# A change to a kernel

A Trainium2 kernel in Tile for eight cores. Each change is traced through the code before it is run; then its result is given, and at the end why.

## The inputs

From the reference program:

~~~python
D_MODEL = 1024
BATCH = 1
SEQ = 512
DEPTH = 1
N_HEADS = 8
HEAD_DIM = 64
ATTN_WIDTH = N_HEADS * HEAD_DIM
MOBA_BLOCK = 256
MOBA_TOPK = 3
MOBA_Q_CHUNK = 64
POOL_WINDOWS = (2, 4, 8, 16)
POOL_GROUPS = len(POOL_WINDOWS)
POOL_WIDTH = D_MODEL // 2
POOL_GROUP_WIDTH = POOL_WIDTH // POOL_GROUPS
N_BRANCHES = 2
IN_WIDTH = 3 * ATTN_WIDTH + POOL_WIDTH + N_BRANCHES * D_MODEL
REL_BUCKETS = 32
REL_MAX_DIST = 128
N_EXPERT_GROUPS = 4
EXPERTS_PER_GROUP = 8
N_EXPERTS = N_EXPERT_GROUPS * EXPERTS_PER_GROUP
EXPERT_TOPK = 2
D_EXPERT = D_MODEL // 2
N_MOD = 6
EPS = 1e-6
NEG_INF = -1e30
kernel_name = "hybrid_moba_pool_hmoe_adaln_block"
_drawn_inputs = setup_float32
def setup_float32(seed: int = 0) -> dict:
    key = jax.random.key(0)
    ks = jax.random.split(key, 22)
    f32 = jnp.float32
    D = D_MODEL
    PGW = POOL_GROUP_WIDTH
    def nrm(k, shape, s):
        return jax.random.normal(k, shape, f32) * s
    return {
        "x": nrm(ks[0], (BATCH, SEQ, D), 1.0),
        "c": nrm(ks[1], (BATCH, D), 1.0),
        "w_ada": nrm(ks[2], (DEPTH, D, N_MOD * D), 0.5 * D ** -0.5),
        "b_ada": nrm(ks[3], (DEPTH, N_MOD * D), 0.02),
        "norm1_g": 1.0 + nrm(ks[4], (DEPTH, D), 0.05),
        "w_in": nrm(ks[5], (DEPTH, D, IN_WIDTH), D ** -0.5),
        "b_gate": nrm(ks[6], (DEPTH, N_BRANCHES * D), 0.02),
        "rel_bias": nrm(ks[7], (REL_BUCKETS, N_HEADS), 0.5),
        "pool_w": nrm(ks[8], (DEPTH, POOL_GROUPS, PGW, PGW), PGW ** -0.5),
        "pool_scale": 1.0 + nrm(ks[9], (DEPTH, POOL_WIDTH), 0.1),
        "w_branch_attn": nrm(ks[10], (DEPTH, ATTN_WIDTH, D), ATTN_WIDTH ** -0.5),
        "w_branch_pool": nrm(ks[11], (DEPTH, POOL_WIDTH, D), POOL_WIDTH ** -0.5),
        "w_out": nrm(ks[12], (DEPTH, D, D), D ** -0.5),
        "norm2_g": 1.0 + nrm(ks[13], (DEPTH, D), 0.05),
        "w_router_group": nrm(ks[14], (DEPTH, D, N_EXPERT_GROUPS), D ** -0.5),
        "b_router_group": nrm(ks[15], (DEPTH, N_EXPERT_GROUPS), 0.01),
        "w_router_expert": nrm(ks[16], (DEPTH, D, N_EXPERTS), D ** -0.5),
        "b_router_expert": nrm(ks[17], (DEPTH, N_EXPERTS), 0.01),
        "w_expert_gate": nrm(ks[18], (DEPTH, N_EXPERTS, D, D_EXPERT), D ** -0.5),
        "w_expert_up": nrm(ks[19], (DEPTH, N_EXPERTS, D, D_EXPERT), D ** -0.5),
        "w_expert_down": nrm(ks[20], (DEPTH, N_EXPERTS, D_EXPERT, D), D_EXPERT ** -0.5),
        "norm_f_g": 1.0 + nrm(ks[21], (D,), 0.05),
    }
def setup_float32(seed=0):
    import zlib
    import numpy as np
    out = dict(_drawn_inputs(seed))
    spreads = {}
    factors = {'b_ada': 3.203,
     'norm1_g': 4.895,
     'b_gate': 8.0,
     'rel_bias': 4.289,
     'pool_scale': 3.345,
     'norm2_g': 3.212,
     'b_router_group': 26.183,
     'b_router_expert': 8.0}
    for name, (base, spread) in spreads.items():
        noise = np.random.default_rng([zlib.crc32(name.encode()), seed]).standard_normal(out[name].shape)
        drawn = base * np.exp(spread * noise) if base else spread * noise
        out[name] = jnp.asarray(drawn.astype(out[name].dtype))
    for name, factor in factors.items():
        out[name] = (out[name] * factor).astype(out[name].dtype)
    return out
def setup_inputs():
    return {k: jnp.asarray(v).astype(jnp.bfloat16) for k, v in setup_float32(0).items()}
~~~

## The kernel

This version passes the check below.

~~~python
import math
import numpy as np
import concourse.bass as bass
from concourse import mybir
DT = mybir.dt
F32, BF, FH = DT.float32, DT.bfloat16, DT.float16
AF = mybir.ActivationFunctionType
ALU = mybir.AluOpType
AX = mybir.AxisListType
GRP = [list(range(8))]
C = 64
def input_shard_spec():
    e = (None, ("core_a", "core_b", "hbm"), None, None)
    return {"w_expert_gate": e, "w_expert_up": e, "w_expert_down": e}
def _bucket(n):
    n = np.maximum(n, 0)
    nf = np.maximum(n, 1).astype(np.float32)
    large = 16 + (np.log(nf / np.float32(16)) / np.float32(math.log(8.0)) * np.float32(16)).astype(np.int32)
    return np.where(n < 16, n, np.minimum(large, 31))
def _consts():
    c = {}
    oh = np.zeros((32, 512), np.float32)
    m = np.arange(512)
    oh[_bucket(511 - m), m] = 1.0
    c["onehot"] = oh
    band = np.zeros((8, 128, 288), np.float32)
    sl, tl = np.arange(128)[:, None], np.arange(144)[None, :]
    for r in range(8):
        w = (2, 4, 8, 16)[r // 2]
        inw = ((tl >= sl) & (tl - sl < w)).astype(np.float32)
        eye = (tl == sl).astype(np.float32)
        band[r, :, 0:144] = inw / np.minimum(tl + 1, w) - eye
        band[r, :, 144:288] = inw / w - eye
    c["band"] = band
    return c
def kernel(tc, ins, outs):
    nc = tc.nc
    out = outs[0]
    V, A, G, PE, SP = nc.vector, nc.scalar, nc.gpsimd, nc.tensor, nc.sync
    pid = nc.partition_id()
    import ml_dtypes
    cs = _consts()
    dr = {"onehot": nc.inline_tensor(cs["onehot"].astype(ml_dtypes.bfloat16), name="c_onehot")}
    dr["band"] = nc.inline_tensor(cs["band"].reshape(1024, 288).astype(np.float16), name="c_band")
    rsc = nc.dram_tensor("rsc", [640], BF)
    from contextlib import ExitStack
    st = ExitStack()
    with st:
        st.enter_context(tc.manual_schedule())
        cpool = st.enter_context(tc.sbuf_pool(name="cpool", bufs=1))
        xpool = st.enter_context(tc.sbuf_pool(name="xpool", bufs=1))
        psp = st.enter_context(tc.psum_pool(name="psp", bufs=8))
        def ps(dt=F32, tag="ps"):
            return psp.tile([128, 512 if dt == F32 else 1024], dt, name=tag, tag=tag, bufs={"ps": 5, "s": 3}[tag])
        def ct(shape, dt, name, pool=None):
            return (pool or cpool).tile(shape, dt, name=name)
        def open_cc(outs_, n):
            es = ExitStack()
            cc = es.enter_context(tc.collective(replica_groups=GRP, shared_outs=[o[:] for o in outs_], sems=n))
            return es, cc
        def send(cc, j, dst, src, pat, form="rearrange", **kw):
            inc = cc.remote_dma_broadcast_einops(dst[:], src[:], remote_sem=cc.sems[j], **{form: pat}, **kw)
            cc.wait_inc(cc.sems[j], inc, acquire=[dst[:]])
        e1 = ExitStack()
        wp = st.enter_context(tc.sbuf_pool(name="wp", bufs=1))
        early = e1.enter_context(tc.sbuf_pool(name="early", bufs=1))
        SYNC = mybir.DependencyInfo(mybir.DependencyClass.Sync, mybir.DependencyReason.DATA)
        chain, named = [], []
        def after(inst, on):
            tc.add_manual_dep(inst.ins, on.ins.name, SYNC, reason="load order")
        def big(dst, src, depth=3):
            i = SP.dma_start(out=dst, in_=src)
            chain.append(i)
            if len(chain) > depth:
                after(i, chain[-1 - depth])
            named.append(i)
            return i
        def pieces(dst, src, n, q, depth=3):
            w = n // q
            for h in range(q):
                big(dst[:, w * h:w * h + w], src[:, w * h:w * h + w], depth)
        def row128(ap):
            return ap.rearrange("(a b) -> a b", b=128)
        adaA = early.tile([128, 8, 256], BF, name="adaA", tag="ap")
        adav = ins["w_ada"][0, :, bass.ds(pid * 256, 256)].rearrange("(k p) n -> p k n", p=128)
        for h in range(2):
            SP.dma_start(out=adaA[:, 4 * h:4 * h + 4], in_=adav[:, 4 * h:4 * h + 4])
        crow = early.tile([8, 128], BF, name="crow")
        A.dma_start(out=crow[:], in_=row128(ins["c"][0]))
        rows = early.tile([128, 128], BF, name="rows")
        V.memset(rows[:], 0.0)
        A.dma_start(out=rows[8:56, :], in_=row128(ins["b_ada"][0]))
        A.dma_start(out=rows[56:64, :], in_=row128(ins["norm1_g"][0]))
        onehot = early.tile([32, 512], BF, name="onehot")
        A.dma_start(out=onehot[:], in_=dr["onehot"][:, :])
        relb = early.tile([32, 1], BF, name="relb")
        SP.dma_start(out=relb[:], in_=ins["rel_bias"][:, bass.ds(pid, 1)])
        x_sb = early.tile([128, 4, 1024], BF, name="x_sb", tag="xw")
        xv = ins["x"][0].rearrange("(t p) f -> p t f", p=128)
        pieces(x_sb, xv, 4, 2)
        one1 = early.tile([1, 8], F32, name="one1")
        V.memset(one1[:], 0.0)
        A.activation(one1[:], one1[:], AF.Tanh)
        wqk = early.tile([128, 8, 4, 64], BF, name="wqk")
        wv = ins["w_in"][0].rearrange("(k p) (w n) -> p k w n", p=128, w=8)
        for w in range(4):
            chain.append(SP.dma_start(out=wqk[:, :, w, :], in_=wv[:, :, w, bass.ds(pid * 64, 64)]))
        wz = early.tile([128, 8, 256], BF, name="wz")
        adaB = wp.tile([128, 8, 512], BF, name="adaB", tag="adaB")
        def loads1a():
            for b in range(2):
                big(wz[:, :, 128 * b:128 * b + 128], ins["w_in"][0, :, 2048 + 1024 * b:3072 + 1024 * b][:, bass.ds(pid * 128, 128)].rearrange("(k p) n -> p k n", p=128))
        def loads1b():
            av = ins["w_ada"][0, :, 2048:6144][:, bass.ds(pid * 512, 512)].rearrange("(k p) n -> p k n", p=128)
            for h in range(2):
                big(adaB[:, 4 * h:4 * h + 4], av[:, 4 * h:4 * h + 4])
        wr = ct([128, 8, 36], BF, "wr")
        brow = ct([64, 36], BF, "brow")
        pwb = wp.tile([64, 8, 128], BF, name="pwb")
        wbp = wp.tile([128, 4, 128], BF, name="wbp")
        wba = wp.tile([128, 4, 128], BF, name="wba")
        wo = wp.tile([128, 8, 1024], BF, name="wo")
        band = early.tile([128, 2, 144], FH, name="band")
        rowb = early.tile([128, 128], BF, name="rowb")
        G.memset(rowb[:], 0.0)
        def loads2():
            SP.dma_start(out=band[:], in_=dr["band"][bass.ds(pid * 128, 128), :].rearrange("p (a b) -> p a b", a=2))
            SP.dma_start(out=rowb[64:72, :], in_=row128(ins["norm2_g"][0]))
            SP.dma_start(out=rowb[72:80, :], in_=row128(ins["norm_f_g"]))
            SP.dma_start(out=rowb[80:84, :], in_=row128(ins["pool_scale"][0]))
            for b in range(2):
                SP.dma_start(out=rowb[84 + b:85 + b, :], in_=ins["b_gate"][0:1, 1024 * b:1024 * b + 1024][:, bass.ds(pid * 128, 128)])
            SP.dma_start(out=pwb[:], in_=ins["pool_w"][0].rearrange("g (h p) n -> p (g h) n", p=64))
            big(wbp[:], ins["w_branch_pool"][0, :, bass.ds(pid * 128, 128)].rearrange("(g q) n -> q g n", q=128))
            big(wba[:], ins["w_branch_attn"][0, :, bass.ds(pid * 128, 128)].rearrange("(q t) n -> q t n", t=4))
            SP.dma_start(out=wr[:, :, 0:4], in_=ins["w_router_group"][0].rearrange("(k p) n -> p k n", p=128))
            SP.dma_start(out=wr[:, :, 4:36], in_=ins["w_router_expert"][0].rearrange("(k p) n -> p k n", p=128))
            SP.dma_start(out=brow[:, 0:4], in_=ins["b_router_group"][0:1, :].broadcast_to([64, 4]))
            SP.dma_start(out=brow[:, 4:36], in_=ins["b_router_expert"][0:1, :].broadcast_to([64, 32]))
            pieces(wo, ins["w_out"][0].rearrange("(k q) n -> q k n", q=128), 8, 8, 4)
        EW = {}
        def load_gu(e, pool):
            g = pool.tile([128, 8, 512], BF, name="eg%d" % e)
            u = pool.tile([128, 8, 512], BF, name="eu%d" % e)
            d = pool.tile([128, 4, 1024], BF, name="ed%d" % e)
            pieces(g, ins["w_expert_gate"][0, e].rearrange("(k p) n -> p k n", p=128), 8, 4, 4)
            pieces(u, ins["w_expert_up"][0, e].rearrange("(k p) n -> p k n", p=128), 8, 4, 4)
            EW[e] = (g, u, d)
        def load_down(e, h):
            hs = slice(512 * h, 512 * h + 512)
            pieces(EW[e][2][:, :, hs], ins["w_expert_down"][0, e].rearrange("(k p) n -> p k n", p=128)[:, :, hs], 4, 2, 4)
        mAg = ct([128, 8, 2], F32, "mAg")
        esA, ccA = open_cc([mAg], 1)
        onesb = ct([128, 128], BF, "onesb")
        G.memset(onesb[:], 1.0)
        ident = ct([128, 128], BF, "ident")
        G.affine_select(ident[:], onesb[:], pattern=[[-1, 128]], compare_op=ALU.is_equal, fill=0.0, base=0, channel_multiplier=1)
        flip = early.tile([128, 128], BF, name="flip")
        G.affine_select(flip[:], onesb[:], pattern=[[1, 128]], compare_op=ALU.is_equal, fill=0.0, base=-127, channel_multiplier=1)
        epsc = ct([128, 1], F32, "epsc")
        G.memset(epsc[:], 1e-6)
        nh = ct([128, 4], F32, "nh")
        G.memset(nh[:], -0.5)
        onesf = ct([128, 128], F32, "onesf")
        G.memset(onesf[:], 1.0)
        identf = ct([128, 128], F32, "identf")
        G.tensor_copy(identf[:], ident[:])
        identh = ct([128, 128], FH, "identh")
        G.tensor_copy(identh[:], ident[:])
        qcol = early.tile([128, 1], F32, name="qcol")
        G.memset(qcol[0:64, :], 0.125)
        G.memset(qcol[64:128, :], 1.0)
        wrm = ct([128, 512], BF, "wrm")
        G.memset(wrm[:], 0.0)
        def warm(n):
            w = ps()
            for i in range(n):
                PE.matmul(w[:], lhsT=wrm[:, 0:128], rhs=wrm[:], start=True, stop=True)
        cp_ = ps(BF)
        PE.transpose(cp_[:, 0:8], crow[:], ident[0:8, 0:8])
        cth = early.tile([128, 8], F32, name="cth")
        A.activation(cth[:], cp_[:, 0:8], AF.Tanh, scale=0.5)
        V.tensor_scalar(cth[:], cth[:], 0.5, 0.5, op0=ALU.mult, op1=ALU.add)
        ca = early.tile([128, 8], F32, name="ca")
        V.tensor_tensor(ca[:], cth[:], cp_[:, 0:8], op=ALU.mult)
        ch = early.tile([128, 8, 2], BF, name="ch")
        V.tensor_copy(ch[:, :, 0], ca[:])
        V.tensor_tensor(ch[:, :, 1], ca[:], ch[:, :, 0], op=ALU.subtract)
        def ada(wt, n, name):
            p = ps()
            first = True
            for k in range(8):
                for j in range(n):
                    PE.matmul(p[:, 2 * j:2 * j + 2], lhsT=wt(k)[:, 128 * j:128 * j + 128], rhs=ch[:, k, :], start=first, stop=(k == 7 and j == n - 1), skip_group_check=True)
                    first = False
            m = early.tile([128, n], F32, name=name)
            V.tensor_reduce(m[:], p[:, 0:2 * n].rearrange("p (n t) -> p n t", t=2), axis=AX.X, op=ALU.add)
            return m
        mA = ada(lambda k: adaA[:, k], 2, "mA")
        send(ccA, 0, mAg, mA, "R p f -> S p R f", form="repeat")
        esA.close()
        mBg = ct([128, 8, 4], F32, "mBg")
        dG = wp.tile([64, 8, 512], FH, name="dG")
        oG = wp.tile([128, 4, 512], FH, name="oG")
        mx_ = wp.tile([128, 16, 64], FH, name="mx_")
        xT = early.tile([128, 8, 512], BF, name="xT")
        ss = early.tile([128, 4], F32, name="ss")
        sqj = early.tile([128, 1024], BF, name="sqj", tag="sw")
        def xt(h, kh):
            tp = ps(BF)
            for kk in range(4):
                for t in range(2):
                    PE.transpose(tp[:, kk * 256 + t * 128:kk * 256 + t * 128 + 128], x_sb[:, 2 * h + t, (4 * kh + kk) * 128:(4 * kh + kk) * 128 + 128], ident[:])
            V.tensor_copy(xT[:, 4 * kh:4 * kh + 4, 256 * h:256 * h + 256], tp[:].rearrange("p (a b) -> p a b", a=4))
        def sqa(t):
            A.activation(sqj[:], x_sb[:, t, :], AF.Square, accum_out=ss[:, t:t + 1])
        rs = early.tile([128, 4], F32, name="rs")
        dgs = []
        def rms(t0_, t1_):
            G.tensor_scalar(ss[:, t0_:t1_], ss[:, t0_:t1_], 1.0 / 1024, 1e-6, op0=ALU.mult, op1=ALU.add)
            G.tensor_tensor(rs[:, t0_:t1_], ss[:, t0_:t1_], nh[:, t0_:t1_], op=ALU.pow)
            for t in range(t0_, t1_):
                dg = early.tile([128, 128], F32, name="dg%d" % t, tag="dg", bufs=4)
                G.tensor_scalar(dg[:], identf[:], rs[:, t:t + 1], None, op0=ALU.mult)
                dgs.append(dg)
        rp = ps()
        PE.matmul(rp[0:1, 0:512], lhsT=relb[:], rhs=onehot[:], start=True, stop=True)
        rrow = early.tile([1, 640], BF, name="rrow")
        G.memset(rrow[:], -1e30)
        V.tensor_copy(rrow[:, 0:512], rp[0:1, 0:512])
        xt(0, 0)
        sqa(0)
        xt(0, 1)
        sqa(1)
        rms(0, 2)
        vtp = ps(BF)
        PE.transpose(vtp[:, 0:128], rows[:], ident[:])
        xt(1, 0)
        vt = ct([128, 128], F32, "vt")
        V.tensor_copy(vt[:], vtp[:, 0:128])
        xt(1, 1)
        sqa(2)
        sqa(3)
        rms(2, 4)
        tb = early.tile([128, 512], BF, name="tb")
        SP.dma_start(out=rsc[:].rearrange("(a b) -> a b", a=1), in_=rrow[:])
        loads1a()
        SP.dma_start(out=tb[:], in_=bass.AP(rsc, 0, [[1, 128], [1, 512]]))
        loads1b()
        loads2()
        n0 = len(named)
        for e in range(3):
            load_gu(e, xpool)
        modA = ct([128, 16], F32, "modA")
        V.tensor_tensor(modA[:], mAg[:].rearrange("p r n -> p (r n)"), vt[:, 8:24], op=ALU.add)
        a1 = ct([128, 8], F32, "a1")
        V.scalar_tensor_tensor(a1[:], modA[:, 8:16], 1.0, vt[:, 56:64], op0=ALU.add, op1=ALU.mult)
        sh = early.tile([128, 8, 2], BF, name="sh")
        V.tensor_copy(sh[:, :, 0], modA[:, 0:8])
        V.tensor_tensor(sh[:, :, 1], modA[:, 0:8], sh[:, :, 0], op=ALU.subtract)
        warm(6)
        wh = early.tile([128, 8, 512], FH, name="wh", tag="xw")
        wl = early.tile([128, 8, 256], FH, name="wl", tag="sw")
        for k in range(8):
            wk = wqk[:, k].rearrange("p a b -> p (a b)")
            A.activation(wh[:, k, 0:256], wk, AF.Copy, scale=a1[:, k:k + 1])
            V.scalar_tensor_tensor(wl[:, k, :], wk, a1[:, k:k + 1], wh[:, k, 0:256], op0=ALU.mult, op1=ALU.subtract)
        for k in range(8):
            G.tensor_scalar(wh[:, k, 256:512], wz[:, k, :], a1[:, k:k + 1], None, op0=ALU.mult)
        bc = early.tile([128, 4], F32, name="bc")
        def biases(b0):
            bp = ps()
            first = True
            for b in (b0, b0 + 1):
                for k in range(8):
                    w = wqk[:, k].rearrange("p a b -> p (a b)")[:, 128 * b:128 * b + 128] if b < 2 else wz[:, k, 128 * b - 256:128 * b - 128]
                    PE.matmul(bp[:, 2 * b:2 * b + 2], lhsT=w, rhs=sh[:, k, :], start=first, stop=(b != b0 and k == 7), skip_group_check=True)
                    first = False
            V.tensor_reduce(bc[:, b0:b0 + 2], bp[:, 2 * b0:2 * b0 + 4].rearrange("p (n t) -> p n t", t=2), axis=AX.X, op=ALU.add)
        biases(0)
        V.tensor_tensor(bc[:, 0:1], bc[:, 0:1], qcol[:], op=ALU.mult)
        rbq = early.tile([128, 512], F32, name="rbq")
        rbc = early.tile([128, 512], F32, name="rbc")
        def proj_mm(p, b, two, k0=0, k1=8):
            for k in range(k0, k1):
                for w in ((wh, wl) if two else (wh,)):
                    PE.matmul(p[:], lhsT=w[:, k, 128 * b:128 * b + 128], rhs=xT[:, k, :], start=(k == 0 and w is wh), stop=(k == 7 and w is ((wh, wl) if two else (wh,))[-1]))
        def proj_ev(p, b):
            t = early.tile([128, 512], F32, name="t%d" % b, tag="t", bufs=2)
            V.tensor_tensor(t[:], p[:], (rbq if b == 0 else rbc)[:], op=ALU.mult)
            return t
        p0 = ps()
        proj_mm(p0, 0, True, 0, 2)
        rb = ps(tag="s")
        for t in range(4):
            PE.matmul(rb[:, t * 128:t * 128 + 128], lhsT=onesf[:], rhs=dgs[t][:], start=True, stop=True)
        A.activation(rbq[:], rb[:], AF.Copy, scale=qcol[:])
        proj_mm(p0, 0, True, 2, 8)
        A.copy(rbc[:], rb[:])
        t0 = proj_ev(p0, 0)
        QS = early.tile([128, 512], FH, name="QS")
        KS = early.tile([128, 512], FH, name="KS")
        KL = early.tile([64, 512], FH, name="KL")
        A.activation(KS[64:128, :], t0[64:128, :], AF.Identity, bias=bc[64:128, 0:1])
        A.activation(QS[0:64, :], t0[0:64, :], AF.Identity, bias=bc[0:64, 0:1])
        V.tensor_copy(KS[0:64, :], KS[64:128, :])
        V.scalar_tensor_tensor(KL[:], t0[64:128, :], bc[64:128, 0:1], KS[64:128, :], op0=ALU.add, op1=ALU.subtract)
        for qs in (slice(384, 512), slice(0, 384)):
            V.scalar_tensor_tensor(QS[64:128, qs], t0[0:64, qs], bc[0:64, 0:1], QS[0:64, qs], op0=ALU.add, op1=ALU.subtract)
        p1 = ps()
        proj_mm(p1, 1, True, 0, 6)
        esB, ccB = open_cc([mBg, dG, oG, mx_], 4)
        PT = early.tile([128, 4, 512], FH, name="PT", tag="ap")
        sP, sS = {}, {}
        def att_s(i):
            n = 128 * (i + 1)
            s = ps(tag="s")
            qs = slice(128 * i, 128 * i + 128)
            PE.matmul(s[:, 0:n], lhsT=flip[:], rhs=tb[:, 512 - n:512], start=True, stop=False)
            PE.matmul(s[:, 0:n], lhsT=QS[:, qs], rhs=KS[:, 0:n], start=False, stop=False)
            PE.matmul(s[:, 0:n], lhsT=QS[0:64, qs], rhs=KL[:, 0:n], start=False, stop=True)
            return s
        def att_p(i, s):
            n = 128 * (i + 1)
            mx = early.tile([128, 1], F32, name="mx%d" % i)
            V.tensor_reduce(mx[:], s[:, 0:n], axis=AX.X, op=ALU.max, negate=True)
            P = early.tile([128, 512], FH, name="P%d" % i, tag="P", bufs=2)
            sm = early.tile([128, 1], F32, name="sm%d" % i)
            A.activation(P[:, 0:n], s[:, 0:n], AF.Exp, bias=mx[:], accum_out=sm[:])
            sP[i], sS[i] = P, sm
        def att_t(i):
            n = 128 * (i + 1)
            tp = ps(FH)
            for k in range(i + 1):
                PE.transpose(tp[:, 128 * k:128 * k + 128], sP[i][:, 128 * k:128 * k + 128], identh[:])
            V.reciprocal(sS[i][:], sS[i][:])
            (V.tensor_copy if i in (3, 0) else A.copy)(PT[:, 0:i + 1, 128 * i:128 * i + 128], tp[:, 0:n].rearrange("p (k q) -> p k q", q=128))
        oR = early.tile([128, 4, 64], FH, name="oR")
        oT = early.tile([64, 512], FH, name="oT")
        def att_o(i, op_):
            for k in range(i + 1):
                PE.matmul(op_[:, 64 * i:64 * i + 64], lhsT=PT[:, k, 128 * i:128 * i + 128], rhs=vS[:, k, 0:64], start=(k == 0), stop=(k == i))
            V.tensor_scalar(oR[:, i, :], op_[:, 64 * i:64 * i + 64], sS[i][:], None, op0=ALU.mult)
        s3 = att_s(3)
        att_p(3, s3)
        s2 = att_s(2)
        proj_mm(p1, 1, True, 6, 8)
        att_p(2, s2)
        t1 = proj_ev(p1, 1)
        s1 = att_s(1)
        pg2 = ps()
        vuT = early.tile([128, 512], FH, name="vuT")
        A.activation(vuT[:], t1[:], AF.Identity, bias=bc[:, 1:2])
        att_p(1, s1)
        att_t(3)
        s0 = att_s(0)
        proj_mm(pg2, 3, False, 0, 2)
        vp = ps(FH)
        for t in range(4):
            PE.transpose(vp[:, 128 * t:128 * t + 128], vuT[:, 128 * t:128 * t + 128], identh[:])
        vS = early.tile([128, 4, 128], FH, name="vS")
        A.copy(vS[:].rearrange("p a b -> p (a b)"), vp[:, 0:512])
        att_p(0, s0)
        att_t(2)
        proj_mm(pg2, 3, False, 2, 4)
        dp = ps()
        for j in range(4):
            n = 144 if j < 3 else 128
            PE.matmul(dp[0:64, 128 * j:128 * j + n], lhsT=vS[:, j, 64:128], rhs=band[:, min(j, 1), 0:n], start=(j == 0), stop=(j == 3), skip_group_check=True)
        dm = early.tile([64, 512], FH, name="dm")
        V.tensor_copy(dm[:], dp[0:64, :])
        send(ccB, 1, dG, dm, "R p f -> S p R f", form="repeat")
        att_t(1)
        op_ = ps()
        att_o(3, op_)
        vtq = ps(BF)
        PE.transpose(vtq[:, 0:128], rowb[:], ident[:])
        vt2 = ct([128, 128], F32, "vt2")
        V.tensor_copy(vt2[:], vtq[:, 0:128])
        mB = ada(lambda k: adaB[:, k], 4, "mB")
        att_o(2, op_)
        att_t(0)
        att_o(1, op_)
        att_o(0, op_)
        oTp = ps(FH)
        for i in (3, 2, 1, 0):
            PE.transpose(oTp[0:64, 128 * i:128 * i + 128], oR[:, i, :], identh[:])
        V.tensor_copy(oT[:], oTp[0:64, 0:512])
        send(ccB, 2, oG, oT, "R (p t) f -> S (R p) t f", form="repeat", sizes=dict(t=4))
        proj_mm(pg2, 3, False, 4, 8)
        biases(2)
        V.tensor_tensor(bc[:, 2:4], bc[:, 2:4], vt2[:, 84:86], op=ALU.add)
        V.tensor_scalar(bc[:, 2:4], bc[:, 2:4], 0.5, None, op0=ALU.mult)
        send(ccB, 0, mBg, mB, "R p f -> S p R f", form="repeat")
        gt = early.tile([128, 2, 512], F32, name="gt")
        pl = early.tile([128, 4, 512], FH, name="pl", tag="pl")
        yp = ps(tag="s")
        for g in range(4):
            pp = ps()
            for h in range(2):
                PE.matmul(pp[:], lhsT=pwb[:, 2 * g + h, :], rhs=dG[:, 2 * g + h, :], start=(h == 0), stop=(h == 1))
            if g % 2:
                V.tensor_scalar(pl[:, g, :], pp[:], vt2[:, 80 + g:81 + g], None, op0=ALU.mult)
            else:
                A.activation(pl[:, g, :], pp[:], AF.Copy, scale=vt2[:, 80 + g:81 + g])
        for b in (3, 2):
            p = pg2 if b == 3 else ps()
            if b == 2:
                proj_mm(p, b, False)
            t = proj_ev(p, b)
            A.activation(gt[:, b - 2, :], t[:], AF.Tanh, scale=0.5, bias=bc[:, b:b + 1])
        for g in range(4):
            PE.matmul(yp[:], lhsT=wbp[:, g, :], rhs=pl[:, g, :], start=(g == 0), stop=(g == 3))
        mp = early.tile([128, 512], F32, name="mp")
        V.scalar_tensor_tensor(mp[:], gt[:, 1, :], 1.0, yp[:], op0=ALU.add, op1=ALU.mult)
        mi = early.tile([128, 512], F32, name="mi")
        mhl = early.tile([128, 2, 512], FH, name="mhl")
        hss = [slice(256 * h, 256 * h + 256) for h in range(2)]
        for hs in hss:
            ya = ps()
            for t in range(4):
                PE.matmul(ya[:, hs], lhsT=wba[:, t, :], rhs=oG[:, t, hs], start=(t == 0), stop=(t == 3))
            V.scalar_tensor_tensor(mi[:, hs], gt[:, 0, hs], 1.0, ya[:, hs], op0=ALU.add, op1=ALU.mult)
            V.tensor_tensor(mi[:, hs], mi[:, hs], mp[:, hs], op=ALU.add)
            A.activation(mhl[:, 0, hs], mi[:, hs], AF.Copy, scale=0.5)
        for hs in hss:
            V.scalar_tensor_tensor(mhl[:, 1, hs], mi[:, hs], 0.5, mhl[:, 0, hs], op0=ALU.mult, op1=ALU.subtract)
        send(ccB, 3, mx_, mhl, "R p t (S c) -> S p (R t) c")
        esB.close()
        modB = ct([128, 32], F32, "modB")
        V.tensor_tensor(modB[:], mBg[:].rearrange("p r n -> p (r n)"), vt[:, 24:56], op=ALU.add)
        a2 = ct([128, 8], F32, "a2")
        V.scalar_tensor_tensor(a2[:], modB[:, 16:24], 1.0, vt2[:, 64:72], op0=ALU.add, op1=ALU.mult)
        gate1, shift2, gate2 = modB[:, 0:8], modB[:, 8:16], modB[:, 24:32]
        sb = ct([128, 8, 2], BF, "sb")
        V.tensor_copy(sb[:, :, 0], shift2)
        V.tensor_tensor(sb[:, :, 1], shift2, sb[:, :, 0], op=ALU.subtract)
        bw = ps()
        for m in range(8):
            for j in range(2):
                PE.matmul(bw[0:64, 0:36], lhsT=sb[:, m, j:j + 1].broadcast_to([128, 64]), rhs=wr[:, m, :], start=(m + j == 0), stop=(m + j == 8))
        brow2 = ct([64, 36], F32, "brow2")
        V.tensor_tensor(brow2[:], bw[0:64, 0:36], brow[:], op=ALU.add)
        xo = ct([128, 8, 64], F32, "xo")
        G.tensor_copy(xo[:], xT[:, :, bass.ds(pid * 64, 64)])
        tri = ct([128, 128], BF, "tri")
        G.affine_select(tri[:], onesb[:], pattern=[[1, 128]], compare_op=ALU.is_gt, fill=0.0, base=0, channel_multiplier=-1)
        iota = ct([128, C], FH, "iota")
        G.iota(iota[:], pattern=[[1, C]], base=0, channel_multiplier=0, allow_small_or_imprecise_dtypes=True)
        sel = ct([128, 16], BF, "sel")
        with nc.allow_low_precision("0/1 values"):
            V.tensor_reduce(sel[:], ident[:].rearrange("p (a j) -> p j a", j=16), axis=AX.X, op=ALU.add)
        warm(5)
        e1.close()
        x3pool = st.enter_context(tc.sbuf_pool(name="x3pool", bufs=1, reuse_waits="tile"))
        load_gu(3, x3pool)
        for h in range(2):
            for e in range(4):
                load_down(e, h)
        e1 = ExitStack()
        early = e1.enter_context(tc.sbuf_pool(name="mid", bufs=1, reuse_waits="tile"))
        xo1 = [ps() for q in range(4)]
        first = [True] * 4
        for h in range(2):
            for m in range(8):
                q = m // 2
                for k in range(4 * h, 4 * h + 4):
                    for j in range(2):
                        PE.matmul(xo1[q][:, 64 * (m % 2):64 * (m % 2) + 64], lhsT=wo[:, k, 128 * m:128 * m + 128], rhs=mx_[:, 2 * k + j, :], start=first[q], stop=(h == 1 and m % 2 == 1 and k == 7 and j == 1), skip_group_check=True)
                        first[q] = False
        h2r = wp.tile([128, 4, 1024], BF, name="h2r", tag="adaB")
        cr = ct([128, 4, 33], F32, "cr")
        esC, ccC = open_cc([h2r, cr], 2)
        x1 = ct([128, 8, 64], F32, "x1")
        sq = early.tile([128, 8, 64], BF, name="sq")
        xh_ = early.tile([128, 8, 64], BF, name="xh_")
        xl_ = early.tile([128, 8, 64], BF, name="xl_")
        xaf = early.tile([128, 8, 64], F32, name="xaf")
        for q in range(4):
            ms = slice(2 * q, 2 * q + 2)
            for m in (2 * q, 2 * q + 1):
                V.scalar_tensor_tensor(x1[:, m], xo1[q][:, 64 * (m % 2):64 * (m % 2) + 64], gate1[:, m:m + 1], xo[:, m], op0=ALU.mult, op1=ALU.add)
            b = [128, 2, 64]
            if q < 2:
                V.tensor_tensor(xh_[:, ms], x1[:, ms], a2[:, ms].unsqueeze(2).broadcast_to(b), op=ALU.mult)
            else:
                for m in (2 * q, 2 * q + 1):
                    A.activation(xh_[:, m], x1[:, m], AF.Copy, scale=a2[:, m:m + 1])
            A.activation(sq[:, ms], x1[:, ms], AF.Square)
            G.tensor_tensor(xaf[:, ms], x1[:, ms], a2[:, ms].unsqueeze(2).broadcast_to(b), op=ALU.mult)
            G.tensor_tensor(xl_[:, ms], xaf[:, ms], xh_[:, ms], op=ALU.subtract)
        htp = [ps(BF, tag="s"), ps(BF)]
        s2p = ps(tag="s")
        for m in range(8):
            PE.transpose(htp[m // 4][0:64, 128 * (m % 4):128 * (m % 4) + 128], xh_[:, m, :], ident[:])
        hrow = early.tile([64, 1024], BF, name="hrow")
        V.tensor_copy(hrow[:, 0:512], htp[0][0:64, 0:512])
        A.copy(hrow[:, 512:1024], htp[1][0:64, 0:512])
        send(ccC, 0, h2r, hrow, "R (p t) f -> S (R p) t f", form="repeat", sizes=dict(t=4))
        for m in range(8):
            PE.matmul(s2p[0:64, 0:1], lhsT=sq[:, m, :], rhs=onesb[:, 0:1], start=(m == 0), stop=(m == 7))
        lg = ps(tag="s")
        i = 0
        for d in (xh_, xl_):
            for m in range(8):
                PE.matmul(lg[0:64, 0:36], lhsT=d[:, m, :], rhs=wr[:, m, :], start=(i == 0), stop=(i == 15))
                i += 1
        g2row = ct([128, 1024], F32, "g2row")
        for h in range(2):
            gp = ps()
            for m in range(4):
                dg = early.tile([128, 128], F32, name="gdg%d" % (4 * h + m), tag="gdg", bufs=4)
                G.tensor_scalar(dg[:], identf[:], gate2[:, 4 * h + m:4 * h + m + 1], None, op0=ALU.mult)
                PE.matmul(gp[:, 128 * m:128 * m + 128], lhsT=onesf[:], rhs=dg[:], start=True, stop=True)
            A.copy(g2row[:, 512 * h:512 * h + 512], gp[:])
        warm(8)
        r2 = early.tile([64, 1], F32, name="r2")
        V.tensor_scalar(r2[:], s2p[0:64, 0:1], 1.0 / 1024, 1e-6, op0=ALU.mult, op1=ALU.add)
        cmb = early.tile([64, 33], F32, name="cmb")
        G.tensor_tensor(cmb[:, 32:33], r2[:], nh[0:64, 0:1], op=ALU.pow)
        z = early.tile([64, 36], F32, name="z")
        V.scalar_tensor_tensor(z[:], lg[0:64, 0:36], cmb[:, 32:33], brow2[:], op0=ALU.mult, op1=ALU.add)
        gm = early.tile([64, 1], F32, name="gm")
        V.tensor_reduce(gm[:], z[:, 0:4], axis=AX.X, op=ALU.max, negate=True)
        pen = early.tile([64, 4], F32, name="pen")
        V.tensor_scalar(pen[:], z[:, 0:4], gm[:], 0.0, op0=ALU.add, op1=ALU.is_lt)
        ge = early.tile([64, 4], F32, name="ge")
        gs = early.tile([64, 1], F32, name="gs")
        A.activation(ge[:], z[:, 0:4], AF.Exp, bias=gm[:], accum_out=gs[:])
        zm = early.tile([64, 4, 8], F32, name="zm")
        V.scalar_tensor_tensor(zm[:], pen[:].unsqueeze(2).broadcast_to([64, 4, 8]), -1e30, z[:, 4:36].rearrange("p (g e) -> p g e", g=4), op0=ALU.mult, op1=ALU.add)
        zmf = zm[:].rearrange("p g e -> p (g e)")
        nm = early.tile([64, 1], F32, name="nm")
        V.tensor_reduce(nm[:], zmf, axis=AX.X, op=ALU.max, negate=True)
        m8 = early.tile([64, 8], F32, name="m8")
        V.max(m8[:], zmf)
        V.reciprocal(gs[:], gs[:])
        ee = early.tile([64, 32], F32, name="ee")
        A.activation(ee[:], zmf, AF.Exp, bias=nm[:])
        den = early.tile([64, 1], F32, name="den")
        em = early.tile([64, 32], F32, name="em")
        V.scalar_tensor_tensor(em[:], zmf, m8[:, 1:2], ee[:], op0=ALU.is_ge, op1=ALU.mult, accum_out=den[:])
        V.reciprocal(den[:], den[:])
        V.tensor_scalar(cmb[:, 0:32], em[:], den[:], gs[:], op0=ALU.mult, op1=ALU.mult)
        send(ccC, 1, cr, cmb, "R (p t) f -> S (R p) t f", form="repeat", sizes=dict(t=4))
        esC.close()
        after(named[n0 + 22], ccC.last_trigger)
        x1h = ct([128, 8, 64], BF, "x1h")
        x1l = ct([128, 8, 64], BF, "x1l")
        G.tensor_copy(x1h[:], x1[:])
        G.tensor_tensor(x1l[:], x1[:], x1h[:], op=ALU.subtract)
        w4 = ct([128, 4, 4], F32, "w4")
        mk = ct([128, 4, 4], BF, "mk")
        V.tensor_scalar(mk[:], cr[:, :, bass.ds(pid * 4, 4)], 0.0, None, op0=ALU.is_gt)
        cp = ps()
        for t in range(4):
            for j in range(t + 1):
                PE.matmul(cp[:, 4 * t:4 * t + 4], lhsT=(tri if j == t else onesb)[:], rhs=mk[:, j, :], start=(j == 0), stop=(j == t))
        pos = ct([128, 16], F32, "pos")
        off = ct([128, 16], F32, "off")
        V.tensor_scalar(off[:], mk[:].rearrange("p t e -> p (t e)"), -4096.0, 4096.0, op0=ALU.mult, op1=ALU.add)
        V.tensor_tensor(pos[:], cp[:, 0:16], off[:], op=ALU.add)
        G.tensor_copy(w4[:], cr[:, :, bass.ds(pid * 4, 4)])
        e1.close()
        lp = st.enter_context(tc.sbuf_pool(name="late", bufs=1, reuse_waits="tile"))
        ydn = [lp.tile([128, 4, 512], BF, name="ydn%d" % i, tag="ydn%d" % i) for i in range(2)]
        S = lp.tile([128, 4, 2, 2, C], FH, name="S")
        SW = lp.tile([128, 4, 2, 2, C], BF, name="SW")
        xg = lp.tile([128, 8, 256], BF, name="xg")
        for r in range(2):
            for t in range(4):
                for e in range(2):
                    c = 4 * t + 2 * r + e
                    V.tensor_scalar(S[:, t, r, e], iota[:], pos[:, c:c + 1], cr[:, t, 32:33], op0=ALU.is_equal, op1=ALU.mult)
        for r in range(2):
            for t in range(4):
                for e in range(2):
                    c = 4 * t + 2 * r + e
                    G.tensor_scalar(SW[:, t, r, e], iota[:], pos[:, c:c + 1], w4[:, t, 2 * r + e:2 * r + e + 1], op0=ALU.is_equal, op1=ALU.mult)
        for r in range(2):
            for h in range(2):
                p = ps()
                for m in range(4):
                    for t in range(4):
                        PE.matmul(p[:, 128 * m:128 * m + 128], lhsT=h2r[:, t, 512 * h + 128 * m:512 * h + 128 * m + 128], rhs=S[:, t, r].rearrange("p e c -> p (e c)"), start=(t == 0), stop=(t == 3))
                if h == 0:
                    V.tensor_tensor(xg[:, 0:4, 128 * r:128 * r + 128], p[:].rearrange("p (m c) -> p m c", m=4), shift2[:, 0:4].unsqueeze(2).broadcast_to([128, 4, 128]), op=ALU.add)
                else:
                    for m in range(4):
                        A.activation(xg[:, 4 + m, 128 * r:128 * r + 128], p[:, 128 * m:128 * m + 128], AF.Identity, bias=shift2[:, 4 + m:5 + m])
        yr = [lp.tile([128, 2, 512], BF, name="yr%d" % i) for i in range(4)]
        esD, ccD = open_cc(yr, 4)
        yS = lp.tile([128, 2, 1024], BF, name="yS")
        acts = {}
        def gate_up(e):
            p = ps(tag="s")
            first = True
            for o, wt in ((0, EW[e][0]), (256, EW[e][1])):
                for f in range(4):
                    for k in range(8):
                        PE.matmul(p[:, o + C * f:o + C * f + C], lhsT=wt[:, k, 128 * f:128 * f + 128], rhs=xg[:, k, C * e:C * e + C], start=first, stop=(o > 0 and f == 3 and k == 7), skip_group_check=True)
                        first = False
            th = lp.tile([128, 4 * C], F32, name="th%d" % e, tag="th", bufs=2)
            A.activation(th[:], p[:, 0:4 * C], AF.Tanh, scale=0.5)
            sg = lp.tile([128, 4 * C], F32, name="sg%d" % e, tag="sg", bufs=2)
            V.scalar_tensor_tensor(sg[:], th[:], 1.0, p[:, 0:4 * C], op0=ALU.add, op1=ALU.mult)
            ac = lp.tile([128, 4, C], BF, name="ac%d" % e)
            V.scalar_tensor_tensor(ac[:].rearrange("p f c -> p (f c)"), sg[:], 0.5, p[:, 256:512], op0=ALU.mult, op1=ALU.mult)
            acts[e] = ac
        def down(pr, h):
            p = ps()
            for e in (2 * pr, 2 * pr + 1):
                lo = C * (e % 2)
                for f in range(4):
                    PE.matmul(p[lo:lo + C, :], lhsT=acts[e][:, f, :], rhs=EW[e][2][:, f, 512 * h:512 * h + 512], start=(f == 0), stop=(f == 3))
            V.tensor_tensor(yS[:, pr, 512 * h:512 * h + 512], p[:], g2row[:, 512 * h:512 * h + 512], op=ALU.mult)
        gate_up(0)
        ST = lp.tile([128, 2, 512], BF, name="ST")
        for pr in range(2):
            tp = ps(BF)
            for t in range(4):
                PE.transpose(tp[:, 128 * t:128 * t + 128], SW[:, t, pr].rearrange("p e c -> p (e c)"), ident[:])
            A.copy(ST[:, pr, :], tp[:, 0:512])
        gate_up(1)
        gate_up(2)
        gate_up(3)
        rq = lp.tile([64, 1], F32, name="rq")
        A.activation(rq[:], epsc[0:64, :], AF.Sqrt)
        yT = []
        for q in range(4):
            y = ps(tag="s" if q < 3 else "ps")[:, 0:128].rearrange("p (m t c) -> p m t c", m=2, t=4)
            for j, d in enumerate((x1h, x1l)):
                PE.matmul(y, lhsT=ident[:], rhs=d[:, 2 * q:2 * q + 2, :].rearrange("p m (c t) -> p m t c", t=4), start=(j == 0), stop=False, skip_group_check=True)
            yT.append(y)
        def comb(h):
            hs = slice(512 * h, 512 * h + 512)
            for t in range(4):
                cb = ps()
                for pr in range(2):
                    PE.matmul(cb[:], lhsT=ST[:, pr, 128 * t:128 * t + 128], rhs=yS[:, pr, hs], start=(pr == 0), stop=(pr == 1))
                (V.tensor_copy if t % 2 == 0 else A.copy)(ydn[h][:, t, :], cb[:])
                if t % 2:
                    j = 2 * h + t // 2
                    send(ccD, j, yr[j], ydn[h][:, t - 1:t + 1], "R (S p) t f -> S (R p) t f")
        down(0, 0)
        down(1, 0)
        down(0, 1)
        down(1, 1)
        comb(0)
        comb(1)
        esD.close()
        sq2 = lp.tile([128, 8, 64], BF, name="sq2")
        xf = lp.tile([128, 8, 64], BF, name="xf")
        s3p = ps()
        fp = [ps(BF) for h in range(2)]
        for h in range(2):
            for q in (2 * h, 2 * h + 1):
                for t in range(4):
                    for m in range(2):
                        f = 128 * (2 * (q % 2) + m)
                        PE.matmul(yT[q][:, m, t, :], lhsT=yr[2 * h + t // 2][:, t % 2, f:f + 128], rhs=sel[:], start=False, stop=(t == 3 and m == 1), skip_group_check=True)
            for q in (2 * h, 2 * h + 1):
                A.activation(sq2[:, 2 * q:2 * q + 2].rearrange("p m (c t) -> p m t c", t=4), yT[q], AF.Square)
            for q in (2 * h + 1, 2 * h):
                V.tensor_tensor(xf[:, 2 * q:2 * q + 2].rearrange("p m (c t) -> p m t c", t=4), yT[q], vt2[:, 72 + 2 * q:74 + 2 * q].unsqueeze(2).unsqueeze(3).broadcast_to([128, 2, 4, 16]), op=ALU.mult)
            for m in range(4 * h, 4 * h + 4):
                PE.matmul(s3p[0:64, 0:1], lhsT=sq2[:, m, :], rhs=onesb[:, 0:1], start=(m == 0), stop=(m == 7))
            for m in (2, 3, 0, 1):
                PE.transpose(fp[h][0:64, 128 * m:128 * m + 128], xf[:, 4 * h + m, :], ident[:])
        r3 = lp.tile([64, 1], F32, name="r3")
        A.activation(r3[:], s3p[0:64, 0:1], AF.Sqrt, scale=1.0 / 1024, bias=epsc[0:64, :])
        V.reciprocal(r3[:], r3[:])
        ov = out[0].rearrange("(q t) f -> q t f", t=4)
        fa = [lp.tile([128, 4, 512], BF, name="fa%d" % h, tag="ydn%d" % h) for h in range(2)]
        esE, ccE = open_cc(fa, 2)
        for h in range(2):
            hs = slice(512 * h, 512 * h + 512)
            fo = lp.tile([64, 512], BF, name="fo%d" % h)
            if h == 0:
                V.tensor_scalar(fo[:], fp[h][0:64, 0:512], r3[:], None, op0=ALU.mult)
            else:
                A.activation(fo[:], fp[h][0:64, 0:512], AF.Copy, scale=r3[:])
            send(ccE, h, fa[h], fo, "R (p t) f -> S (R p) t f", form="repeat", sizes=dict(t=4))
        esE.close()
        for h in range(2):
            SP.dma_start(out=ov[:, :, 512 * h:512 * h + 512], in_=fa[h][:])
~~~

## The check

Each version is built for the chip and then run in the instruction-level simulator with its race detector on. The run must end, and the outputs must be finite and agree with the reference within bounds. A version can fail by a data race, a semaphore race, a deadlock, NaN or inf, wrong values, a read of memory that it has not written, or a refusal by the build. The simulator fills memory that was never written with NaN and refuses most reads of bytes that still belong to an earlier tile. Tile gives a tile its slot at its first write; tiles of one tag take their slots in the order in which the code first writes them, while other ready work may be reordered; a deadlock over slots is found when the kernel is built.

## Change 1, to the kernel above

~~~diff
--- before.py
+++ after.py
@@ -373,21 +373,25 @@
         att_t(1)
         op_ = ps()
         att_o(3, op_)
+        proj_mm(pg2, 3, False, 4, 8)
+        att_t(0)
+        pg1 = ps()
+        proj_mm(pg1, 2, False, 0, 2)
+        att_o(1, op_)
+        att_o(0, op_)
+        proj_mm(pg1, 2, False, 2, 4)
+        oTp = ps(FH)
+        for i in (3, 2, 1, 0):
+            PE.transpose(oTp[0:64, 128 * i:128 * i + 128], oR[:, i, :], identh[:])
+        V.tensor_copy(oT[:], oTp[0:64, 0:512])
+        send(ccB, 2, oG, oT, "R (p t) f -> S (R p) t f", form="repeat", sizes=dict(t=4))
+        proj_mm(pg1, 2, False, 4, 8)
         vtq = ps(BF)
         PE.transpose(vtq[:, 0:128], rowb[:], ident[:])
         vt2 = ct([128, 128], F32, "vt2")
         V.tensor_copy(vt2[:], vtq[:, 0:128])
         mB = ada(lambda k: adaB[:, k], 4, "mB")
         att_o(2, op_)
-        att_t(0)
-        att_o(1, op_)
-        att_o(0, op_)
-        oTp = ps(FH)
-        for i in (3, 2, 1, 0):
-            PE.transpose(oTp[0:64, 128 * i:128 * i + 128], oR[:, i, :], identh[:])
-        V.tensor_copy(oT[:], oTp[0:64, 0:512])
-        send(ccB, 2, oG, oT, "R (p t) f -> S (R p) t f", form="repeat", sizes=dict(t=4))
-        proj_mm(pg2, 3, False, 4, 8)
         biases(2)
         V.tensor_tensor(bc[:, 2:4], bc[:, 2:4], vt2[:, 84:86], op=ALU.add)
         V.tensor_scalar(bc[:, 2:4], bc[:, 2:4], 0.5, None, op0=ALU.mult)
@@ -404,9 +408,7 @@
             else:
                 A.activation(pl[:, g, :], pp[:], AF.Copy, scale=vt2[:, 80 + g:81 + g])
         for b in (3, 2):
-            p = pg2 if b == 3 else ps()
-            if b == 2:
-                proj_mm(p, b, False)
+            p = pg2 if b == 3 else pg1
             t = proj_ev(p, b)
             A.activation(gt[:, b - 2, :], t[:], AF.Tanh, scale=0.5, bias=bc[:, b:b + 1])
         for g in range(4):
@@ -427,6 +429,7 @@
             V.scalar_tensor_tensor(mhl[:, 1, hs], mi[:, hs], 0.5, mhl[:, 0, hs], op0=ALU.mult, op1=ALU.subtract)
         send(ccB, 3, mx_, mhl, "R p t (S c) -> S p (R t) c")
         esB.close()
+        warm(8)
         modB = ct([128, 32], F32, "modB")
         V.tensor_tensor(modB[:], mBg[:].rearrange("p r n -> p (r n)"), vt[:, 24:56], op=ALU.add)
         a2 = ct([128, 8], F32, "a2")
@@ -469,7 +472,7 @@
                         PE.matmul(xo1[q][:, 64 * (m % 2):64 * (m % 2) + 64], lhsT=wo[:, k, 128 * m:128 * m + 128], rhs=mx_[:, 2 * k + j, :], start=first[q], stop=(h == 1 and m % 2 == 1 and k == 7 and j == 1), skip_group_check=True)
                         first[q] = False
         h2r = wp.tile([128, 4, 1024], BF, name="h2r", tag="adaB")
-        cr = ct([128, 4, 33], F32, "cr")
+        cr = ct([128, 4, 32], F32, "cr")
         esC, ccC = open_cc([h2r, cr], 2)
         x1 = ct([128, 8, 64], F32, "x1")
         sq = early.tile([128, 8, 64], BF, name="sq")
@@ -493,10 +496,6 @@
         s2p = ps(tag="s")
         for m in range(8):
             PE.transpose(htp[m // 4][0:64, 128 * (m % 4):128 * (m % 4) + 128], xh_[:, m, :], ident[:])
-        hrow = early.tile([64, 1024], BF, name="hrow")
-        V.tensor_copy(hrow[:, 0:512], htp[0][0:64, 0:512])
-        A.copy(hrow[:, 512:1024], htp[1][0:64, 0:512])
-        send(ccC, 0, h2r, hrow, "R (p t) f -> S (R p) t f", form="repeat", sizes=dict(t=4))
         for m in range(8):
             PE.matmul(s2p[0:64, 0:1], lhsT=sq[:, m, :], rhs=onesb[:, 0:1], start=(m == 0), stop=(m == 7))
         lg = ps(tag="s")
@@ -505,21 +504,17 @@
             for m in range(8):
                 PE.matmul(lg[0:64, 0:36], lhsT=d[:, m, :], rhs=wr[:, m, :], start=(i == 0), stop=(i == 15))
                 i += 1
-        g2row = ct([128, 1024], F32, "g2row")
-        for h in range(2):
-            gp = ps()
-            for m in range(4):
-                dg = early.tile([128, 128], F32, name="gdg%d" % (4 * h + m), tag="gdg", bufs=4)
-                G.tensor_scalar(dg[:], identf[:], gate2[:, 4 * h + m:4 * h + m + 1], None, op0=ALU.mult)
-                PE.matmul(gp[:, 128 * m:128 * m + 128], lhsT=onesf[:], rhs=dg[:], start=True, stop=True)
-            A.copy(g2row[:, 512 * h:512 * h + 512], gp[:])
         warm(8)
         r2 = early.tile([64, 1], F32, name="r2")
         V.tensor_scalar(r2[:], s2p[0:64, 0:1], 1.0 / 1024, 1e-6, op0=ALU.mult, op1=ALU.add)
-        cmb = early.tile([64, 33], F32, name="cmb")
-        G.tensor_tensor(cmb[:, 32:33], r2[:], nh[0:64, 0:1], op=ALU.pow)
+        G.tensor_tensor(r2[:], r2[:], nh[0:64, 0:1], op=ALU.pow)
+        hrow = early.tile([64, 1024], BF, name="hrow")
+        V.tensor_scalar(hrow[:, 0:512], htp[0][0:64, 0:512], r2[:], None, op0=ALU.mult)
+        A.activation(hrow[:, 512:1024], htp[1][0:64, 0:512], AF.Copy, scale=r2[:])
+        send(ccC, 0, h2r, hrow, "R (p t) f -> S (R p) t f", form="repeat", sizes=dict(t=4))
+        cmb = early.tile([64, 32], F32, name="cmb")
         z = early.tile([64, 36], F32, name="z")
-        V.scalar_tensor_tensor(z[:], lg[0:64, 0:36], cmb[:, 32:33], brow2[:], op0=ALU.mult, op1=ALU.add)
+        V.scalar_tensor_tensor(z[:], lg[0:64, 0:36], r2[:], brow2[:], op0=ALU.mult, op1=ALU.add)
         gm = early.tile([64, 1], F32, name="gm")
         V.tensor_reduce(gm[:], z[:, 0:4], axis=AX.X, op=ALU.max, negate=True)
         pen = early.tile([64, 4], F32, name="pen")
@@ -541,10 +536,18 @@
         em = early.tile([64, 32], F32, name="em")
         V.scalar_tensor_tensor(em[:], zmf, m8[:, 1:2], ee[:], op0=ALU.is_ge, op1=ALU.mult, accum_out=den[:])
         V.reciprocal(den[:], den[:])
-        V.tensor_scalar(cmb[:, 0:32], em[:], den[:], gs[:], op0=ALU.mult, op1=ALU.mult)
+        V.tensor_scalar(cmb[:], em[:], den[:], gs[:], op0=ALU.mult, op1=ALU.mult)
         send(ccC, 1, cr, cmb, "R (p t) f -> S (R p) t f", form="repeat", sizes=dict(t=4))
         esC.close()
         after(named[n0 + 22], ccC.last_trigger)
+        g2row = ct([128, 1024], F32, "g2row")
+        for h in range(2):
+            gp = ps()
+            for m in range(4):
+                dg = early.tile([128, 128], F32, name="gdg%d" % (4 * h + m), tag="gdg", bufs=4)
+                V.tensor_scalar(dg[:], identf[:], gate2[:, 4 * h + m:4 * h + m + 1], None, op0=ALU.mult)
+                PE.matmul(gp[:, 128 * m:128 * m + 128], lhsT=onesf[:], rhs=dg[:], start=True, stop=True)
+            A.copy(g2row[:, 512 * h:512 * h + 512], gp[:])
         x1h = ct([128, 8, 64], BF, "x1h")
         x1l = ct([128, 8, 64], BF, "x1l")
         G.tensor_copy(x1h[:], x1[:])
@@ -564,19 +567,16 @@
         e1.close()
         lp = st.enter_context(tc.sbuf_pool(name="late", bufs=1, reuse_waits="tile"))
         ydn = [lp.tile([128, 4, 512], BF, name="ydn%d" % i, tag="ydn%d" % i) for i in range(2)]
-        S = lp.tile([128, 4, 2, 2, C], FH, name="S")
+        S = lp.tile([128, 4, 2, 2, C], BF, name="S")
         SW = lp.tile([128, 4, 2, 2, C], BF, name="SW")
+        posv = pos[:].rearrange("p (t r e) -> p t r e", t=4, r=2)
+        w4v = w4[:].rearrange("p t (r e) -> p t r e", r=2)
         xg = lp.tile([128, 8, 256], BF, name="xg")
+        bs = [128, 4, 2, C]
         for r in range(2):
-            for t in range(4):
-                for e in range(2):
-                    c = 4 * t + 2 * r + e
-                    V.tensor_scalar(S[:, t, r, e], iota[:], pos[:, c:c + 1], cr[:, t, 32:33], op0=ALU.is_equal, op1=ALU.mult)
+            V.tensor_tensor(S[:, :, r], iota[:].unsqueeze(1).unsqueeze(1).broadcast_to(bs), posv[:, :, r].unsqueeze(3).broadcast_to(bs), op=ALU.is_equal)
         for r in range(2):
-            for t in range(4):
-                for e in range(2):
-                    c = 4 * t + 2 * r + e
-                    G.tensor_scalar(SW[:, t, r, e], iota[:], pos[:, c:c + 1], w4[:, t, 2 * r + e:2 * r + e + 1], op0=ALU.is_equal, op1=ALU.mult)
+            G.tensor_tensor(SW[:, :, r], S[:, :, r], w4v[:, :, r].unsqueeze(3).broadcast_to(bs), op=ALU.mult)
         for r in range(2):
             for h in range(2):
                 p = ps()
~~~

### Trace

1. The diff, hunk by hunk.
 - Hunk 1 (after `att_o(3, op_)`): moves `proj_mm(pg2, 3, False, 4, 8)`, `att_t(0)`, `att_o(1)`, `att_o(0)`, the `oTp` transposes, the `oT` copy and the `dG`/`oG` batch's send 2 upward. It adds `pg1 = ps()` with block 2 in three k ranges. `vtq`, `mB` and `att_o(2, op_)` stay where they were, now below send 2. Buffers: `oR`, `oT`, `op_`, `PT`; tag "ps".
 - Hunk 2: the gate loop uses `pg1`.
 - Hunk 3: `warm(8)` after `esB.close()`.
 - Hunk 4: `cr` becomes [128, 4, 32].
 - Hunks 5 and 6: `hrow` and send 0 move below the rms; `g2row` leaves; `r2` is raised to the power in place; `cmb` is [64, 32].
 - Hunk 7: `cmb` is written whole; `g2row` returns after `esC.close()`, with its diagonals on `V`.
 - Hunk 8: `S` becomes BF, unscaled, from broadcast `tensor_tensor`; `SW` is made from `S`.

2. `pg1`: is its k coverage whole? The ranges 0:2, 2:4 and 4:8 give k = 0..7. `start=(k == 0 and w is wh)` fires once, at k=0. `stop` fires at k=7. Each matmul writes 512 fp32, one bank. Its weights are `wh[:, k, 256:384]`, which the `G.tensor_scalar(wh[:, k, 256:512], ...)` loop wrote earlier. `pg2` likewise has 0:2, 2:4 and 4:8. Both accumulators are whole.

3. "ps" slots: five. Live over hunk 1 are `pg2`, `op_` and `pg1`, so two remain for `tp` of `att_t(0)`, `oTp`, `vtq` and the `ada` bank. Each of those has one copy or reduce that frees it before or soon after the next is wanted. In the pool loop `pg2` and `pg1` are held and three slots serve the four `pp` banks, each evacuated into `pl`. No cycle appears: none of those readers waits on a later "ps" tile.

4. `oR` by hand. Who writes it? Only `att_o`: `V.tensor_scalar(oR[:, i, :], op_[:, 64 * i:64 * i + 64], sS[i][:], ...)`. The calls in the new text order are:
 - `att_o(3, op_)` writes `oR[:, 3, :]`.
 - `att_o(1, op_)` writes `oR[:, 1, :]`.
 - `att_o(0, op_)` writes `oR[:, 0, :]`.
 - Then `for i in (3, 2, 1, 0): PE.transpose(oTp[0:64, 128 * i:128 * i + 128], oR[:, i, :], identh[:])`.
 - Later, after `vtq` and `mB = ada(...)`, comes `att_o(2, op_)`, which writes `oR[:, 2, :]`.

 First trip, i=3: 128 partitions by 64 halves, written. Second trip, i=2: reads columns 128 to 191 of `oR`, and no instruction issued so far has written them. Trips i=1 and i=0 read written columns.

5. Could another line fill those bytes? `oR = early.tile([128, 4, 64], FH, name="oR")` has its own name and default tag, is allocated once, and gets no memset. No send lands in it. Before the diff `att_o(2, op_)` stood above `att_t(0)`, so all four slices preceded the transposes. After the diff it does not.

6. Could dependency tracking put the later write first? `att_o(2)` is a write after the i=2 read in program order, so tracking yields a write-after-read edge that keeps the write behind the read. The kernel also enters `tc.manual_schedule()`. Reordering ready work does not turn that edge around. The transpose therefore reads `oR[:, 2, :]` before its only writer on every schedule. No race is involved, since the two accesses are ordered; the order is the wrong one.

7. What follows? The memory is the first-opened `early` pool's, never written, so it holds NaN. A transpose is a matmul against the identity on TensorE, so query columns 256 to 383 of `oTp` take the fill, and the copy into `oT` reads them. The read of unwritten bytes comes first; the NaN is its consequence.

8. Remaining `op_` question: does the late `att_o(2)` spoil its bank? Its `start=(k == 0)` clears the bank's written bits, but groups 3, 1 and 0 are complete by then, and the Trainium skill's PSUM page says clearing touches bits, not data. Columns 128 to 191 are disjoint from theirs. Clean.

9. `att_o(0)` and `att_o(1)` inputs: `PT` for i=1 from `att_t(1)` above, for i=0 from `att_t(0)`, both earlier. `vS` is earlier too.

10. `biases(2)` still precedes the `bc[:, 2:4]` operations and the gate loop; `vt2` is written before its `vt2[:, 84:86]` read. Closed by the order of the lines.

11. Tag "s" has three slots: `htp[0]`, `s2p` and `lg`. `htp[0]` is now held until `hrow`, after `r2`. `r2` needs only `s2p`, and `lg` is the third slot, so three fit. The `ps` tile `htp[1]` with the four `xo1` banks makes five; `warm(8)`'s `w` needs an `xo1` bank, freed by the `x1` operations.

12. Shapes: `cr` [128, 4, 32] against `cmb` [64, 32], with `sizes=dict(t=4)`: f = 32 on both. No `cr[:, t, 32:33]` remains. `r2` is written by `V`, then by `G` in place, before `hrow` and `z` read it. `hrow` now carries the factor that `S` carried, so `xg` keeps its meaning.

13. `S[:, :, r]` has shape [128, 4, 2, 64], matching `iota` broadcast over two dims and `posv[:, :, r]` broadcast over the last: three free dims each, all in SBUF and starting at partition 0. `pos` up to about 4608 is exact in fp32, and unselected rows carry the 4096 offset beyond 63. `SW` on `G` reads only SBUF, as that engine requires. `S` at BF holds exact 0 and 1.

14. `g2row` diagonals are still in `early` (the `mid` pool), above its `e1.close()`, and `g2row` is written before `down` reads it.

15. Weighing: one fault, certain on every schedule: the i=2 transpose reads `oR[:, 2, :]` ahead of its only writer. The hierarchical changes at the end trace clean. The forecast is a failure as a read of never-written memory, with NaN downstream as the next most likely label.

Verdict before the run: it reads memory that it has not written, or goes out of bounds (chance of passing: 3 in 100).

### Result

The version produced NaN or inf.

~~~text
concourse.bass_interp.WorkerFailure: Worker process crashed during simulation: 1 (exit code 1), 2 (exit code 1), 3 (exit code 1), 4 (exit code 1), 5 (exit code 1), 6 (exit code 1), 7 (exit code 1), 8 (exit code 1)
Worker 1 raised bass_rust.NonfiniteError: ps_565 has 8192 nan elements, 25%
(The other workers' errors are in this exception's `raised`, and on stderr.)
~~~

## Trying a fix

Step 4 found it. In `oTp[0:64, 0:512]`, 32768 elements, the i=2 transpose fills 64 × 128 = 8192, the message's 25%; `ps_565` is thus `oTp`. The only writer of `oR[:, 2, :]` has to precede the transposes.

~~~diff
--- before.py
+++ after.py
@@ -375,4 +375,5 @@
         att_o(3, op_)
         proj_mm(pg2, 3, False, 4, 8)
+        att_o(2, op_)
         att_t(0)
         pg1 = ps()
@@ -392,5 +393,4 @@
         V.tensor_copy(vt2[:], vtq[:, 0:128])
         mB = ada(lambda k: adaB[:, k], 4, "mB")
-        att_o(2, op_)
         biases(2)
         V.tensor_tensor(bc[:, 2:4], bc[:, 2:4], vt2[:, 84:86], op=ALU.add)
~~~

All four slices of `oR` are now written before `oTp` reads them, in the passing kernel's order 3, 2, 1, 0. `att_t(2)` and `vS` come earlier, and no bank or SBUF byte is added. What remains is what the NaN hid, among it the late `hrow` send, the broadcast `S` and `SW`, and their rounding. Shapes, dtypes and slot counts trace clean, so a pass is likely. Chance of passing: 88 in 100.

The patched version passed the check.

The run confirms that moving `att_o(2, op_)` above the transposes cures the fault: the write of `oR[:, 2, :]` now stands above its read. Only the late placement of that call is given up. The other hunks passed together in the simulator, none tested alone, and the patched version was not run on a chip. That `ps_565` is `oTp` rests on the sizes; the message names no instruction.

## Why change 1 failed

The deciding rule comes from the code: a loop that reads all the slices of a tile needs each slice's writer above it. That NaN is the fill is the checker's stated rule. Before the change `att_o(2, op_)` stood above `att_t(0)`, which protected the transposes.

A chip is harmed too (not run): the failing version transposes leftover SBUF bytes, sends them to every core as queries 256 to 383, and never sends `oT` again after the late call.

The trace in hindsight. Step 4 decided it, by listing the `att_o` calls in text order. Steps 5 and 6 closed the two escapes, another writer and a reordering. The forecast in step 15 and the verdict missed: they put the label of a never-written read first, and the run gave NaN or inf, which step 15 had second. The result settles how this unwritten read surfaces: as NaN in a PSUM tile, not as a refused read. The patched version passed with the other changes in place, which supports steps 9 to 14 in the simulator; it no longer has the late `att_o(2, op_)`, so it does not test step 8. The trace named no second fault.

To carry over. When calls that each fill one slice of a shared tile are moved around a loop that reads all the slices, list the writer of every slice and check that each stands above the read.
